# Reordered routing tail on the vector and scalar engines for the last token tile, with filler matmuls on the tensor engine around the routing table

A Trainium2 kernel in raw Bass, reviewed for correctness before it was run.

## The reference

~~~python
import jax, jax.numpy as jnp
from jax import lax
import numpy as np
D_MODEL = 1024
BATCH = 1
SEQ = 1024
DEPTH = 1
ATT_HEADS = 8
ATT_HEAD_DIM = 64
ATT_WIDTH = ATT_HEADS * ATT_HEAD_DIM
Q_BLOCK = 128
CONV_WIDTH = 512
CONV_TAPS = 31
SC_WIDTH = 512
SC_TAPS = 3
N_BRANCH = 3
_IN_SIZES = (ATT_WIDTH, ATT_WIDTH, ATT_WIDTH, ATT_HEADS,
             CONV_WIDTH, CONV_WIDTH, SC_WIDTH, SC_WIDTH, SC_WIDTH)
IN_COLS = sum(_IN_SIZES)
IN_SPLITS = [sum(_IN_SIZES[:i + 1]) for i in range(len(_IN_SIZES) - 1)]
N_EXPERTS = 32
N_GROUPS = 8
EXPERTS_PER_GROUP = N_EXPERTS // N_GROUPS
TOP_K = 2
EXPERT_FF = 512
DISPATCH_BLOCK = 256
DEEPNORM_ALPHA = (2 * DEPTH) ** 0.25
DEEPNORM_BETA = (8 * DEPTH) ** -0.25
LN_EPS = 1e-5
kernel_name = "fox_conformer_shortconv_grouped_moe_deepnorm"
def layer_norm(x, g, b):
    xf = x.astype(jnp.float32)
    mu = jnp.mean(xf, axis=-1, keepdims=True)
    xc = xf - mu
    var = jnp.mean(xc * xc, axis=-1, keepdims=True)
    y = xc * lax.rsqrt(var + LN_EPS) * g.astype(jnp.float32) + b.astype(jnp.float32)
    return y.astype(x.dtype)
def causal_depthwise_conv(x, w):
    taps, chans = w.shape
    return lax.conv_general_dilated(
        x, w[:, None, :].astype(x.dtype), window_strides=(1,),
        padding=((taps - 1, 0),), dimension_numbers=("NWC", "WIO", "NWC"),
        feature_group_count=chans)
def fox_attention(q, k, v, f_logit):
    B, S, H, Dh = q.shape
    scale = Dh ** -0.5
    c = jnp.cumsum(jax.nn.log_sigmoid(f_logit.astype(jnp.float32)), axis=1)
    c = jnp.transpose(c, (0, 2, 1))
    q = jnp.transpose(q, (0, 2, 1, 3))
    k = jnp.transpose(k, (0, 2, 1, 3))
    v = jnp.transpose(v, (0, 2, 1, 3))
    outs = []
    for i in range(S // Q_BLOCK):
        lo, hi = i * Q_BLOCK, (i + 1) * Q_BLOCK
        qb = q[:, :, lo:hi]
        kb = k[:, :, :hi]
        vb = v[:, :, :hi]
        s = jnp.einsum("bhqd,bhkd->bhqk", qb, kb).astype(jnp.float32) * scale
        s = s + c[:, :, lo:hi, None] - c[:, :, None, :hi]
        mask = (lo + jnp.arange(Q_BLOCK))[:, None] >= jnp.arange(hi)[None, :]
        s = jnp.where(mask, s, -jnp.inf)
        p = jax.nn.softmax(s, axis=-1).astype(vb.dtype)
        outs.append(jnp.einsum("bhqk,bhkd->bhqd", p, vb))
    o = jnp.concatenate(outs, axis=2)
    return jnp.transpose(o, (0, 2, 1, 3)).reshape(B, S, H * Dh)
def hybrid_mixer(x, w_in, b_forget, conv_w, conv_b, conv_ln_g, conv_ln_b, sc_w,
                 w_branch, w_gate, b_gate, w_out):
    B, S, _ = x.shape
    z = x @ w_in
    q, k, v, f, glu_a, glu_g, sc_b, sc_c, sc_h = jnp.split(z, IN_SPLITS, axis=-1)
    shp = (B, S, ATT_HEADS, ATT_HEAD_DIM)
    br_att = fox_attention(q.reshape(shp), k.reshape(shp), v.reshape(shp), f + b_forget)
    u = glu_a * jax.nn.sigmoid(glu_g)
    u = causal_depthwise_conv(u, conv_w) + conv_b
    br_conv = jax.nn.silu(layer_norm(u, conv_ln_g, conv_ln_b))
    br_sc = sc_b * causal_depthwise_conv(sc_c * sc_h, sc_w)
    merged = None
    for n, br in enumerate((br_att, br_conv, br_sc)):
        gate = jax.nn.sigmoid(x @ w_gate[n] + b_gate[n])
        term = gate * (br @ w_branch[n])
        merged = term if merged is None else merged + term
    return merged @ w_out
def grouped_moe(x, w_router, b_router, w_up, w_down):
    B, S, D = x.shape
    T = B * S
    M = DISPATCH_BLOCK
    xt = x.reshape(T, D)
    logits = (xt @ w_router).astype(jnp.float32) + b_router.astype(jnp.float32)
    probs = jax.nn.softmax(logits, axis=-1).reshape(T, N_GROUPS, EXPERTS_PER_GROUP)
    vals, idx = lax.top_k(probs, TOP_K)
    best = jnp.argmax(vals.sum(-1), axis=-1)
    sel_vals = jnp.take_along_axis(vals, best[:, None, None], axis=1)[:, 0]
    sel_idx = jnp.take_along_axis(idx, best[:, None, None], axis=1)[:, 0] \
        + best[:, None] * EXPERTS_PER_GROUP
    gates = sel_vals / jnp.sum(sel_vals, axis=-1, keepdims=True)
    A = T * TOP_K
    e_flat = sel_idx.reshape(A).astype(jnp.int32)
    g_flat = gates.reshape(A)
    tok_flat = jnp.arange(A, dtype=jnp.int32) // TOP_K
    order = jnp.argsort(e_flat)
    e_sorted = e_flat[order]
    counts = jnp.bincount(e_flat, length=N_EXPERTS).astype(jnp.int32)
    padded = (counts + M - 1) // M * M
    pad_end = jnp.cumsum(padded)
    pad_start = pad_end - padded
    start = jnp.cumsum(counts) - counts
    dest = pad_start[e_sorted] + jnp.arange(A, dtype=jnp.int32) - start[e_sorted]
    n_blocks = (A + N_EXPERTS * (M - 1) + M - 1) // M
    P = n_blocks * M
    slot_tok = jnp.full((P,), T, jnp.int32).at[dest].set(tok_flat[order])
    slot_gate = jnp.zeros((P,), jnp.float32).at[dest].set(g_flat[order])
    block_expert = jnp.minimum(
        jnp.searchsorted(pad_end, jnp.arange(n_blocks, dtype=jnp.int32) * M, side="right"),
        N_EXPERTS - 1)
    x_pad = jnp.concatenate([xt, jnp.zeros((1, D), xt.dtype)], axis=0)
    xs = x_pad[slot_tok].reshape(n_blocks, M, D)
    def expert_block(args):
        xb, e = args
        a, g = jnp.split(xb @ w_up[e], 2, axis=-1)
        return (jax.nn.silu(g) * a) @ w_down[e]
    ys = lax.map(expert_block, (xs, block_expert)).reshape(P, D)
    out = jax.ops.segment_sum(ys * slot_gate[:, None].astype(ys.dtype), slot_tok,
                              num_segments=T + 1)[:T]
    return out.reshape(B, S, D)
def setup_inputs(seed: int = 0) -> dict:
    key = jax.random.key(seed)
    ks = jax.random.split(key, 24)
    f32 = jnp.float32
    L, D = DEPTH, D_MODEL
    nrm = lambda k, shape: jax.random.normal(k, shape, f32)
    x = nrm(ks[0], (BATCH, SEQ, D))
    w_in = nrm(ks[1], (L, D, IN_COLS)) * D ** -0.5
    b_forget = 3.0 + 0.1 * nrm(ks[2], (L, ATT_HEADS))
    conv_w = nrm(ks[3], (L, CONV_TAPS, CONV_WIDTH)) * CONV_TAPS ** -0.5
    conv_b = 0.02 * nrm(ks[4], (L, CONV_WIDTH))
    conv_ln_g = 1.0 + 0.02 * nrm(ks[5], (L, CONV_WIDTH))
    conv_ln_b = 0.02 * nrm(ks[6], (L, CONV_WIDTH))
    sc_w = nrm(ks[7], (L, SC_TAPS, SC_WIDTH)) * SC_TAPS ** -0.5
    w_branch = nrm(ks[8], (L, N_BRANCH, ATT_WIDTH, D)) * (ATT_WIDTH ** -0.5 * DEEPNORM_BETA)
    w_gate = nrm(ks[9], (L, N_BRANCH, D, D)) * D ** -0.5
    b_gate = 0.02 * nrm(ks[10], (L, N_BRANCH, D))
    w_out = nrm(ks[11], (L, D, D)) * (D ** -0.5 * DEEPNORM_BETA)
    ln1_g = 1.0 + 0.02 * nrm(ks[12], (L, D))
    ln1_b = 0.02 * nrm(ks[13], (L, D))
    w_up = nrm(ks[14], (L, N_EXPERTS, D, 2 * EXPERT_FF)) * D ** -0.5
    w_down = nrm(ks[15], (L, N_EXPERTS, EXPERT_FF, D)) * (EXPERT_FF ** -0.5 * DEEPNORM_BETA)
    ln2_g = 1.0 + 0.02 * nrm(ks[16], (L, D))
    ln2_b = 0.02 * nrm(ks[17], (L, D))
    w_router = nrm(ks[18], (D, N_EXPERTS)) * D ** -0.5
    b_router = 0.01 * nrm(ks[19], (N_EXPERTS,))
    return {"x": x, "w_in": w_in, "b_forget": b_forget, "conv_w": conv_w,
            "conv_b": conv_b, "conv_ln_g": conv_ln_g, "conv_ln_b": conv_ln_b,
            "sc_w": sc_w, "w_branch": w_branch, "w_gate": w_gate, "b_gate": b_gate,
            "w_out": w_out, "ln1_g": ln1_g, "ln1_b": ln1_b, "w_up": w_up,
            "w_down": w_down, "ln2_g": ln2_g, "ln2_b": ln2_b,
            "w_router": w_router, "b_router": b_router}
def reference(x, w_in, b_forget, conv_w, conv_b, conv_ln_g, conv_ln_b, sc_w,
              w_branch, w_gate, b_gate, w_out, ln1_g, ln1_b, w_up, w_down,
              ln2_g, ln2_b, w_router, b_router):
    for l in range(DEPTH):
        h = hybrid_mixer(x, w_in[l], b_forget[l], conv_w[l], conv_b[l], conv_ln_g[l],
                         conv_ln_b[l], sc_w[l], w_branch[l], w_gate[l], b_gate[l], w_out[l])
        x = layer_norm(DEEPNORM_ALPHA * x + h, ln1_g[l], ln1_b[l])
        m = grouped_moe(x, w_router, b_router, w_up[l], w_down[l])
        x = layer_norm(DEEPNORM_ALPHA * x + m, ln2_g[l], ln2_b[l])
    return x
_drawn_inputs = setup_inputs
def setup_inputs(seed=0):
    import zlib
    import numpy as np
    out = dict(_drawn_inputs(seed))
    spreads = {}
    factors = {'b_forget': 34.808,
     'conv_b': 3.859,
     'conv_ln_g': 4.329,
     'conv_ln_b': 7.729,
     'b_gate': 5.446,
     'ln2_g': 8.203,
     'ln2_b': 8.23}
    for name, (base, spread) in spreads.items():
        noise = np.random.default_rng([zlib.crc32(name.encode()), seed]).standard_normal(out[name].shape)
        drawn = base * np.exp(spread * noise) if base else spread * noise
        out[name] = __import__('jax').numpy.asarray(drawn.astype(out[name].dtype))
    for name, factor in factors.items():
        out[name] = (out[name] * factor).astype(out[name].dtype)
    return out
~~~

## The kernel before

This version passed the check below.

Parts that the change does not touch are left out, as marked.

~~~python
import numpy as np
import concourse.bass as bass
from concourse import mybir
from contextlib import ExitStack
FP32 = mybir.dt.float32
FP32R = mybir.dt.float32r
BF16 = mybir.dt.bfloat16
I32 = mybir.dt.int32
ALU = mybir.AluOpType
ACT = mybir.ActivationFunctionType
AX = mybir.AxisListType
P = 128
SEQ = 1024
D = 1024
KT = D // P
TT = SEQ // P
HALF = 512
HEADS, DH = 8, 64
W = 512
CT = W // P
CTAPS, STAPS = 31, 3
NBR = 3
# ... lines 23 to 25 left out
KC = 4
RING = 4
ROW_CONVW = 0
ROW_SCW = CTAPS
ROW_CONVB = ROW_SCW + STAPS
ROW_LNG = ROW_CONVB + 1
ROW_LNB = ROW_LNG + 1
ROW_BGATE = ROW_LNB + 1
ROWS = ROW_BGATE + NBR * D // W
NE, NG, EPG, TOPK = 32, 8, 4, 2
FF = 512
NBLK = NE + (SEQ * TOPK) // P
NB1 = NBLK + 1
NO_TOK = 4 * SEQ
UPT, DNT = D // P, FF // P
XT = UPT + DNT
RSPL = 6
RING_KB = (80, 88, 96, 104, 144, 152, 160, 168, 176, 116, 192, 132, 124, 184, 64)
GRP = 2
NOV = NB1 - NE
RRAW = len(RING_KB)
STATIC = NE - 1
O_PIECE = 8
ALPHA = 2.0 ** 0.25
EPS = 1e-5
MASKED = -1e30
KB = 1024
PASSES = 3
CONV_LINKS = CTAPS + STAPS
LN_D = 5
KINDS = ("g", "a", "c", "h", "b", "q", "k", "v")
COL = dict(g=G0, a=A0, c=C0, h=H0, b=B0, q=Q0, k=K0, v=V0)
NCH = 2 * len(KINDS)
CB = CT * NCH
GT = 2 * KT
CC = CB + 2 * GT
STEPS = HEADS * TT
ORDER = (7, 0, 6, 1, 5, 2, 4, 3)
PAIRED = {2: 0, 3: 1, 6: 2, 7: 3}
AUG = DH + 4
STREAM = [("g", 0, 0), ("g", 0, 1), ("g", 1, 0), ("g", 1, 1), ("b", 0, 0)]
# ... lines 67 to 69 left out
CE = CC + len(STREAM)
POS = {_w: CC + _p for _p, _w in enumerate(STREAM)}
def program(nc, x, w_in, b_forget, conv_w, conv_b, conv_ln_g, conv_ln_b, sc_w,
# ... lines 73 to 78 left out
    def sem(name):
        return ctx.enter_context(nc.semaphore(name))
    with ctx:
        ctx.enter_context(nc.sbuf_tensor("whole_map", [P, 207 * KB // 4], FP32))
# ... lines 83 to 226 left out
        ps = ctx.enter_context(nc.psum_tensor("ps", [P, 8, HALF], FP32))
        forget_d = nc.dram_tensor("forget_d", [HEADS, 2, 4, SEQ], FP32, kind="Internal").ap()
        qkv_d = nc.dram_tensor("qkv_d", [3, W, SEQ], FP32, kind="Internal").ap()
        gates_d = nc.dram_tensor("gates_d", [GT, P, SEQ], FP32, kind="Internal").ap()
        conv_d = nc.dram_tensor("conv_d", [W, SEQ], FP32, kind="Internal").ap()
        sc_d = nc.dram_tensor("sc_d", [W, SEQ], FP32, kind="Internal").ap()
        x1_d = nc.dram_tensor("x1_d", [SEQ, D], FP32, kind="Internal").ap()
        z_d = nc.dram_tensor("z_d", [SEQ, D + 1], FP32, kind="Internal").ap()
# ... lines 235 to 288 left out
        RTURN = STATIC - raw_count(STATIC, 0)
# ... lines 290 to 480 left out
        def _(pool):
            nc.gpsimd.memset(ident[:], 0.0).then_inc(consts, 1)
            nc.gpsimd.memset(mask_b[:, 0:P], 0.0).then_inc(consts, 1)
            nc.gpsimd.memset(mask_b[:, P:2 * P], MASKED).then_inc(consts, 1)
# ... lines 485 to 489 left out
            pool.wait_ge(consts, 5)
            nc.gpsimd.tensor_copy(ident_b[:], ident[:]).then_inc(consts, 1)
            nc.gpsimd.memset(eps[:], EPS).then_inc(consts, 1)
            nc.gpsimd.memset(upad[:, 0:CTAPS - 1], 0.0).then_inc(pads, 1)
            nc.gpsimd.memset(hpad[:, 0:STAPS - 1], 0.0).then_inc(pads, 1)
            def store_qkv(i):
                done = first_out if i == 0 else qkv_out
                for s, ok in ((0, evac[1]), (1, evac[0]), (2, evac[1])):
                    pool.wait_ge(ok, i * (len(KINDS) // 2) + (4 if s == 0 else 5))
                    pool.dma_start(qkv_d[s, i * P:(i + 1) * P, :], qkv[:, s * CT + i, :]).then_inc(done, 16)
            def split_qk(h):
                u = h % 2
                pool.wait_ge(qk_h, 3 * h + 2)
                nc.gpsimd.tensor_tensor(k_two[u][DH:P, :], k_raw[DH:P, :], k_two[u][DH:P, :], ALU.subtract).then_inc(qk_l, 1)
                nc.gpsimd.tensor_tensor(q_low[u][0:DH, :], q_raw[0:DH, :], q_dup[u][0:DH, :], ALU.subtract).then_inc(qk_l, 1)
            def load_aug(h):
                if h >= 2:
                    pool.wait_ge(s_ok, TT * (h - 1))
                for s, dst in ((0, q_low[h % 2]), (1, k_aug[h % 2])):
                    pool.dma_start(dst[DH:AUG, :], forget_d[h, s]).then_inc(aug_in[h % 2], 16)
            def store_gate(m):
                pool.wait_ge(tanh_ok, 2 * m + 4)
                pool.dma_start(gates_d[m], gate_t[:, m % 2, :]).then_inc(gate_out[m % 2], 16)
            for i in range(CT):
                if i == 3:
                    pool.wait_ge(f_dve, 6)
                    for side, row, src in ((0, 0, f_hi), (0, 1, f_lo), (0, 2, fc), (0, 3, fc),
                                           (1, 0, fe), (1, 1, fe), (1, 2, f_hi), (1, 3, f_lo)):
                        pool.dma_start(forget_d[:, side, row, :], src[:]).then_inc(forget_out, 16)
                    pool.wait_ge(forget_out, 128)
                    load_aug(0)
# ... lines 521 to 554 left out
            pool.wait_ge(wo_l, KT)
            def steps(dst, pattern, base, channel_multiplier):
                nc.gpsimd.iota(dst, pattern, base=base, channel_multiplier=channel_multiplier,
                               allow_small_or_imprecise_dtypes=True).then_inc(r_const, 1)
            pool.wait_ge(merge_ok, NBR * KT)
            steps(gneg[:], [[-1, NG]], NG, 0)
# ... lines 561 to 572 left out
            with nc.gpsimd.Fori(0, TT) as t:
                pool.wait_ge(x1s_ok, t + 1)
                pool.sem_inc(passed, 1)
                pool.dma_start(z_d[bass.ds(t * P, P), 0:D], x1_scaled[:]).then_inc(z_init, 16)
                pool.dma_start(z_d[bass.ds(t * P, P), D:D + 1], x1_sum[:, bass.ds(t, 1)], allow_slow_non_contiguous=True).then_inc(z_init, 16)
            def gather(b):
                if isinstance(b, int):
# ... lines 580 to 610 left out
            pool.sem_inc(row_ok, NE - 4)
            pool.wait_ge(x1_out, 16 * TT)
            pool.wait_ge(xg_zero, 1)
            pool.wait_ge(r_done, 1)
# ... lines 615 to 631 left out
        def _(pe):
# ... lines 633 to 640 left out
            HALVES = ((0, 0, HALF), (1, HALF, 2 * HALF))
# ... lines 642 to 672 left out
            for i in range(CT):
                for c in range(NCH):
# ... lines 675 to 681 left out
                    if i == 0 and c == 7:
                        pe.wait_ge(wf_l, 1)
                        product(lambda h, n: ps[0:HEADS, 6 + h, :],
                                [(lambda k, w=w: w[:, k, :], lambda k, a, b, v=v: v[:, k, a:b])
                                 for w, v in ((wf_hi, xt_hi), (wf_hi, xt_lo), (wf_lo, xt_hi))],
                                range(KT), HALVES, True, (0, 1)).then_inc(f_mm, 1)
            def scores(n):
                head, r = n // TT, ORDER[n % TT]
# ... lines 690 to 704 left out
                nc.tensor.matmul(out[:, m0:nk], ident_b[:], mask_b[:, 0:nk - m0],
                                 start=False, stop=True).then_inc(s_ok, 1)
            def transpose_p(n):
                pe.wait_ge(norm_ok, n + 1)
# ... lines 709 to 773 left out
            def branch_mm(t):
# ... lines 775 to 786 left out
                product(lambda h, n: ps[:, b_bank(t) + h, :],
                        [(lambda k, w=w: w[:, c % RING, k, :], lambda k, a, b, v=v: v[:, k, a:b])
                         for w, v in ((w_hi, bh), (w_hi, bl), (w_lo, bh))],
                        range(CT), HALVES, True, (0, 1)).then_inc(w_used, 1)
            def ln_in(t):
                if t == 0:
# ... lines 793 to 839 left out
            def route_x(t):
                pe.wait_ge(x1_ok, t + 1)
                if t >= 1:
                    pe.wait_ge(rt_c, t)
                for k in range(KT):
                    last = nc.tensor.transpose(tiles(4)[:, k, :], x1[:, k * P:(k + 1) * P], ident[:])
                last.then_inc(rt_t1, 1)
            def route_y():
                pe.wait_ge(y1_ok, TT)
                pe.wait_ge(rt_c, TT - 1)
                for k in range(KT):
                    last = nc.tensor.transpose(tiles(4)[:, k, :], y1[:, k * P:(k + 1) * P], ident[:])
                    if k % KC == KC - 1:
                        last.then_inc(rt_t1, 1)
            def route_const():
                pe.wait_ge(y1_ok, TT - 1)
                pe.wait_ge(fold_ok, 1)
                nc.tensor.matmul(ps[:, 2, 0:2 * NE], ones_e[:, 0:1].to_broadcast([P, P]), wsum[:].rearrange("p c e -> p (c e)"), start=True, stop=False)
                nc.tensor.matmul(ps[:, 2, NE:2 * NE], one_f[:], b_rt[:], start=False, stop=True).then_inc(fold_ok, 1)
            def route_last():
                for k in range(KT):
                    if k % KC == 0:
                        pe.wait_ge(rt_c, TT + k // KC)
                    last = nc.tensor.matmul(ps[:, 3, 0:NE], x1t[:, k, :], w_gain[:, k, :], start=k == 0, stop=k == KT - 1)
                last.then_inc(rt_mm, 1)
            def route_mm(t):
                pe.wait_ge(rt_c, t + 1)
# ... lines 867 to 872 left out
                for k in range(KT):
                    last = nc.tensor.matmul(lg, x1t[:, k, :], w_rt[:, k, :], start=False, stop=k == KT - 1)
                last.then_inc(rt_mm, 1)
            def route_rank(g, bank=7):
                pe.wait_ge(r_sel, g + 1)
                rank = ps[:, bank, 0:GRP * NE]
                nc.tensor.matmul(rank, tri_b[:], sel_b[:, g * GRP:(g + 1) * GRP, :].rearrange("p t e -> p (t e)"), start=True, stop=False)
                nc.tensor.matmul(rank, one_b[:], prev_b[:, g * GRP:(g + 1) * GRP, :].rearrange("p t e -> p (t e)"),
                                 start=False, stop=True).then_inc(r_cnt, 1)
            def route_table(g):
                pe.wait_ge(r_vals, g + 1)
# ... lines 884 to 886 left out
                                                vals[:, g, k, t].rearrange("p c e -> p (c e)"),
                                                start=g + k + t == 0, stop=g == TT // GRP - 1 and k == TOPK - 1 and t == GRP - 1)
                return last
            SPLIT = 6
            project(0, 0, KT)
            pe.wait_ge(par6_in, 96)
            for t in range(1, TT):
                if t in (4, 6):
                    project(t, 0, 3)
                    route_rank(t // 2 - 2)
                    project(t, 3, SPLIT)
                else:
                    project(t, 0, SPLIT)
                route_x(t - 1)
                if t == TT - 1:
                    route_const()
                project(t, SPLIT, KT)
                route_mm(t - 1)
            route_y()
            route_rank(2)
            route_last()
            pe.wait_ge(r_vals, 3)
            for g in range(3):
                route_table(g)
            route_rank(3, 5)
            route_table(3).then_inc(r_tab, 1)
            def overflow_mm(i):
                pe.wait_ge(o_vals, i + 1)
                nc.tensor.matmul(ps[:, 7, 10 * NE:10 * NE + 2 * NOV], by_rank_o[:, i % 2], vals_o[:, i % 2].rearrange("p c b -> p (c b)"),
                                 start=i == 0, stop=i == TOPK * TT - 1).then_inc(o_tab, 1)
            def weights(n, s0, stat, s, banks, nk):
                pe.wait_ge(e_all, n + 1)
                sh, sl = stat
                for m, (st, w) in enumerate(((sh, e_hi), (sh, e_lo), (sl, e_hi))):
                    for h in range(2):
                        last = nc.tensor.matmul(ps[:, banks + h, :], st[:, s, :], w[:, s0 % RSPL, h * HALF:(h + 1) * HALF],
                                                start=s == 0 and m == 0, stop=s == nk - 1 and m == PASSES - 1)
                last.then_inc(e_used, 1)
            def transpose_x(b):
                pe.wait_ge(xg_in, 16 * (b + 1))
                for k in range(KT):
                    last = nc.tensor.transpose(tiles(4)[:, k, :], xg[:, k * P:(k + 1) * P], ident[:])
                last.then_inc(tx_ok, 1)
            def transpose_h(b):
                pe.wait_ge(hid_ok, b + 1)
                for k in range(DNT):
                    last = nc.tensor.transpose(ps[:, 6, k * P:(k + 1) * P], hid[:, k * P:(k + 1) * P], ident[:])
                last.then_inc(th_ok, 1)
            def expert_step(b):
                pe.wait_ge(xe_l, b + 1)
                pe.wait_ge(hid_ok, b)
                for s in range(XT):
                    if s == UPT // 2:
                        transpose_h(b - 1)
                    if s == UPT:
                        transpose_x(b + 1)
                        pe.wait_ge(ht_l, b)
                        pe.wait_ge(ye_ok, b)
                    if s < UPT:
                        weights(item(b, s), UPT + s, (xe_hi, xe_lo), s, 0, UPT)
                    else:
                        weights(item(b, s), UPT + s, (ht_hi, ht_lo), s - UPT, 2, DNT)
            transpose_x(0)
            pe.wait_ge(r_done, 2)
            nc.tensor.matmul(ps[:, 7, 8 * NE:9 * NE], one_b[:], prev_b[:, TT, :], start=True, stop=True).then_inc(o_tab, 1)
            pe.wait_ge(xe_l, 1)
            for s in range(UPT):
                weights(s, s, (xe_hi, xe_lo), s, 0, UPT)
            transpose_x(1)
            for b in range(1, STATIC):
                expert_step(b)
                if O_PIECE < b <= O_PIECE + TOPK * TT:
                    overflow_mm(b - O_PIECE - 1)
            pe.wait_ge(r_done, 3)
            last_b = nc.tensor.value_load(last_i[0:1, 0:1], min_val=NE - 1, max_val=NBLK - 1)
            with nc.tensor.Fori(STATIC, last_b + 1) as b:
                expert_step(b)
            transpose_h(last_b)
            pe.wait_ge(ht_l, last_b + 1)
            for s in range(DNT):
                weights(item(last_b + 1, s), UPT + s, (ht_hi, ht_lo), s, 0, DNT)
        @block.scalar
        def _(act):
# ... lines 970 to 993 left out
            def forget(part):
# ... lines 995 to 1000 left out
                elif part == 2:
                    act.wait_ge(f_act, 2)
                    nc.scalar.activation(fc[:], fe[:], ACT.Exp, scale=-1.0).then_inc(f_act, 1)
                else:
                    act.wait_ge(f_act, 3)
# ... lines 1006 to 1115 left out
            for p, (kind, j, half) in enumerate(STREAM):
# ... lines 1117 to 1128 left out
                if j == 1:
                    act.wait_ge(ln_stats, 2 * TT)
                    act.wait_ge(consts, 7)
                    nc.scalar.activation(rstd3[:], aggr3[:, :, 1:2].rearrange("p t a -> p (t a)"), ACT.Sqrt, bias=eps[:]).then_inc(std3, 1)
                if j in (3, 4):
                    for t in range(4 * (j - 3), 4 * (j - 3) + 4):
# ... lines 1135 to 1149 left out
            def split_ms(t, k0=0, k1=KT):
                if t >= 2:
                    act.wait_ge(y_mm, t - 1)
                nc.scalar.activation(ms_hi[t % 2][:, k0:k1], merged[:, k0:k1, t * P:(t + 1) * P], ACT.Copy, scale=0.5).then_inc(ms_h, 1)
            def norm6(t):
                act.wait_ge(ln6, LN_D * t + 3)
                nc.scalar.activation(stat[:, 0, 14:15], stat[:, 0, 13:14], ACT.Sqrt, bias=eps[:]).then_inc(std6, 1)
            def copy_x1t(t):
                act.wait_ge(rt_t1, t + 1)
                if t >= 1:
                    act.wait_ge(rt_mm, t)
                nc.scalar.activation(x1t[:], tiles(4), ACT.Copy).then_inc(rt_c, 1)
            act.wait_ge(merge_ok, NBR * KT - KC)
# ... lines 1163 to 1165 left out
            split_ms(1)
            def exponent(t, src):
                nc.scalar.activation(e_p[:, t % GRP].rearrange("p g e -> p (g e)"), src, ACT.Exp,
                                     bias=top[:, 0, t % GRP:t % GRP + 1]).then_inc(r_exp, 1)
            def scale_x1(t):
                if t >= 1:
                    act.wait_ge(z_init, 32 * t)
                act.wait_ge(x1_ok, t + 1)
                nc.scalar.activation(x1_scaled[:], x1[:], ACT.Copy, scale=ALPHA, accum_out=x1_sum[:, t:t + 1]).then_inc(x1s_ok, 1)
            for t in range(TT - 1):
                norm6(t)
                if t + 2 < TT:
                    split_ms(t + 2)
                if t in (2, 4, 6):
                    act.wait_ge(r_max, t // 2)
                    for u in range(GRP):
                        exponent(t - 2 + u, ps[:, 6, u * NE:(u + 1) * NE])
                copy_x1t(t)
                scale_x1(t)
            act.wait_ge(fold_ok, 2)
            nc.scalar.activation(fold[:].rearrange("p c e -> p (c e)"), ps[:, 2, 0:2 * NE], ACT.Copy).then_inc(fold_ok, 1)
            act.wait_ge(rt_mm, TT - 1)
            for i in range(2):
                act.wait_ge(rt_t1, TT + i)
                nc.scalar.activation(x1t[:, i * KC:(i + 1) * KC], tiles(4 + i, 1), ACT.Copy).then_inc(rt_c, 1)
            act.wait_ge(r_max, 4)
            exponent(TT - 2, ps[:, 6, 0:NE])
            norm6(TT - 1)
            nc.scalar.activation(stat[:, 1, 0:1], eps[:], ACT.Exp)
            act.wait_ge(r_max, 5)
            exponent(TT - 1, lg_last[:])
            scale_x1(TT - 1)
            def split_first(s):
                act.wait_ge(eraw_in[s // 2], 16)
                act.wait_ge(e_used, s + 1)
                nc.scalar.activation(e_hi[:, s % RSPL, :], e_raw[s // 2][:, s % 2, :], ACT.Copy).then_inc(e_h, 1)
            def split(b, s, count=None):
                r = raw_slot(b, s)
                act.wait_ge(eraw_in[r], 16 * (raw_count(b, s) if count is None else count))
                act.wait_ge(e_used, item(b, s) + 1)
                nc.scalar.activation(e_hi[:, (UPT + s) % RSPL, :], e_raw[r][:, s % 2, :], ACT.Copy).then_inc(e_h, 1)
            def split_x(b):
                act.wait_ge(tx_ok, b + 2)
                nc.scalar.activation(xe_hi[:], tiles(4), ACT.Copy).then_inc(xe_h, 1)
            def silu(b, n_up):
                act.wait_ge(e_used, n_up + RSPL)
                nc.scalar.activation(sil[:], ps[:, 1, :], ACT.Silu).then_inc(sil_ok, 1)
# ... lines 1213 to 1253 left out
            for t in range(TT):
                st = zst[:, t, :]
                act.wait_ge(tile_in[t], 32)
                nc.scalar.activation(st[:, 1:2], zin[:, t, D:D + 1], ACT.Copy, scale=-1.0 / D).then_inc(z_mean, 1)
                act.wait_ge(z_mean, t + 1)
                nc.scalar.activation(zsq[:], zin[:, t, 0:D], ACT.Square, bias=st[:, 1:2], accum_out=st[:, 2:3]).then_inc(z_var, 1)
                act.wait_ge(z_var, t + 1)
                nc.scalar.activation(st[:, 3:4], st[:, 2:3], ACT.Sqrt, scale=1.0 / D, bias=eps[:]).then_inc(std9, 1)
        @block.vector
        def _(dve):
# ... lines 1264 to 1283 left out
            def split_x_in(t):
                dve.wait_ge(xt_h, t + 1)
                rows_ = slice(t * P, (t + 1) * P)
                nc.vector.tensor_tensor(xt_lo[:, :, rows_], tiles(x_bank(t)), xt_hi[:, :, rows_], ALU.subtract).then_inc(xt_l, 1)
            def columns():
                dve.wait_ge(wf_h, 1)
                nc.vector.tensor_tensor(wf_lo[:], wf_raw[:], wf_hi[:], ALU.subtract).then_inc(wf_l, 1)
                dve.wait_ge(cols_t, 1)
                nc.vector.tensor_copy(cols[:], ps[:, 4, 0:CT * ROWS].rearrange("p (j r) -> p r j", j=CT)).then_inc(cols_ok, 1)
                dve.wait_ge(cols_ok, 1)
                nc.vector.tensor_scalar(cols[:, ROW_BGATE:ROWS, :], cols[:, ROW_BGATE:ROWS, :], 0.5, None, ALU.mult).then_inc(cols_ok, 1)
                dve.wait_ge(pads, 2)
            def take_out(i, tile, link):
                kind, b = KINDS[tile], 2 * (tile % 2)
                if kind not in "ahb":
# ... lines 1299 to 1314 left out
            def split_w(c):
                dve.wait_ge(hi_ok, c + 1)
                nc.vector.tensor_tensor(w_lo[:, c % RING], w_raw[:, c % RING], w_hi[:, c % RING], ALU.subtract).then_inc(lo_ok, 1)
            f_link = Chain(f_dve)
            def forget(part):
# ... lines 1320 to 1357 left out
            def maximum(n):
                dve.wait_ge(s_ok, n + 1)
                nc.vector.tensor_reduce(rmax[:, n % 2:n % 2 + 1], s_bank(n)[:, 0:ntiles(ORDER[n % TT]) * P], AX.X, ALU.max,
                                        negate=True).then_inc(max_ok, 1)
            def normalize(n):
                dve.wait_ge(exp_ok, n + 1)
                nc.vector.reciprocal(rinv[:, n % 2:n % 2 + 1], rsum[:, n % 2:n % 2 + 1]).then_inc(inv_ok, 1)
                dve.wait_ge(inv_ok, n + 1)
                cut = prob[n % 2][:, 0:ntiles(ORDER[n % TT]) * P]
                nc.vector.tensor_scalar(cut, cut, rinv[:, n % 2:n % 2 + 1], None, ALU.mult).then_inc(norm_ok, 1)
            def split_pt(n):
                r = ORDER[n % TT]
                dve.wait_ge(pt_h, n + 1)
                cut = (slice(None), slice(0, ntiles(r)), slice((r % 2) * P, (r % 2 + 1) * P))
                nc.vector.tensor_tensor(pt_lo[n % 2][cut], tiles(4)[:, 0:ntiles(r), :], pt_hi[n % 2][cut], ALU.subtract).then_inc(pt_l, 1)
            def split_v(i, half):
                dve.wait_ge(v_h, 2 * i + 2 - half)
                rows_ = slice(half * KC, (half + 1) * KC)
                nc.vector.tensor_tensor(v_two[:, rows_, 1:3, :], tiles(4)[:, KC:2 * KC, :].rearrange("p k (u d) -> p k u d", d=DH),
                                        v_two[:, rows_, 0:4:3, :], ALU.subtract).then_inc(v_l, 1)
            def output(n):
                head, r, j = n // TT, ORDER[n % TT], attended(n)
# ... lines 1380 to 1400 left out
            def split_wo(k):
                dve.wait_ge(wo_h, k + 1)
                nc.vector.tensor_tensor(wo_lo[:, k, :], wo_raw[:, k % 3, :], wo_hi[:, k, :], ALU.subtract).then_inc(wo_l, 1)
            def merge(t):
                dve.wait_ge(w_used, POS["b", t, 0] + 1 + RING)
                gate, dst = gate_s[t % 2], merged[:, t % KT, :]
                if t < KT:
                    dve.wait_ge(gate_ok, t + 1)
                    if t == 0:
                        for u in range(2):
                            dve.wait_ge(gate_out[u], 16 * GT // 2)
                    nc.vector.scalar_tensor_tensor(dst, gate[:], 1.0, flat(b_bank(t)), ALU.add, ALU.mult).then_inc(merge_ok, 1)
                else:
                    dve.wait_ge(gate_in[t % 2], 16 * ((t - KT) // 2 + 1))
                    nc.vector.scalar_tensor_tensor(gate[:], gate[:], 1.0, flat(b_bank(t)), ALU.add, ALU.mult).then_inc(merge_chain, 1)
                    dve.wait_ge(merge_chain, t - KT + 1)
                    nc.vector.tensor_tensor(dst, dst, gate[:], ALU.add).then_inc(merge_ok, 1)
            def split_ms(t, halves=(0, KC)):
                dve.wait_ge(ms_h, t + 2 if halves[-1] else 1)
                for k in halves:
                    nc.vector.scalar_tensor_tensor(ms_lo[t % 2][:, k:k + KC], merged[:, k:k + KC, t * P:(t + 1) * P], 0.5,
                                                   ms_hi[t % 2][:, k:k + KC], ALU.mult, ALU.subtract).then_inc(ms_l, 1)
            split_w(CC + 2)
            split_w(CC + 3)
# ... lines 1425 to 1427 left out
            for k in range(CT):
                dve.wait_ge(br_h, k + 1)
                nc.vector.tensor_tensor(br_lo[:, k], o_att[:, k], br_hi[:, k], ALU.subtract).then_inc(br_l, 1)
            link = Chain(ln_dve)
            for p, (kind, j, half) in enumerate(STREAM):
# ... lines 1433 to 1444 left out
                if j == 1:
                    dve.wait_ge(ln_stats, TT)
                    for t in range(TT):
                        nc.vector.bn_aggr(aggr3[:, t, :], stat3[:, t, 0:6]).then_inc(ln_stats, 1)
                    dve.wait_ge(std3, 1)
                    link(nc.vector.reciprocal(rstd3[:], rstd3[:]))
                    for t in range(TT):
                        nc.vector.tensor_scalar(yln[:, t, :], yln[:, t, :], aggr3[:, t, 0:1], rstd3[:, t:t + 1],
                                                ALU.subtract, ALU.mult).then_inc(ln_dve, 1)
                if j == 5:
                    for k in range(CT):
                        dve.wait_ge(br_h, CT + k + 1)
                        nc.vector.tensor_tensor(cv_lo[:, k], conv[:, k], cv_hi[:, k], ALU.subtract).then_inc(br_l, 1)
                if KT <= j < 2 * KT:
                    split_wo(j - KT)
                if j == NBR * KT - 2:
                    split_ms(0, (0,))
                if KT + 2 <= j < KT + 2 + CT:
                    k = j - KT - 2
                    dve.wait_ge(br_h, 2 * CT + k + 1)
                    nc.vector.tensor_tensor(br_lo[:, k], sc_raw[:, k], br_hi[:, k], ALU.subtract).then_inc(br_l, 1)
            def centre(src, dst, st, gain, link, std, count):
                link(nc.vector.bn_stats(st[:, 0:6], src[:, 0:HALF]))
                nc.vector.bn_stats(st[:, 6:12], src[:, HALF:D]).then_inc(link.s, 1)
                link.wait()
                dve.sem_inc(passed, 1)
                link(nc.vector.bn_aggr(st[:, 12:14], st[:, 0:12]))
                link(nc.vector.scalar_tensor_tensor(dst, src, st[:, 12:13], gain, ALU.subtract, ALU.mult))
                dve.wait_ge(std, count)
                link(nc.vector.reciprocal(st[:, 14:15], st[:, 14:15]))
            def residual(t):
                dve.wait_ge(y_mm, t + 1)
                dve.wait_ge(xres_in[t % 2], 16 * (t // 2 + 1))
                nc.vector.scalar_tensor_tensor(y1[:], x_res[t % 2][:], ALPHA, flat(2 - 2 * (t % 2)), ALU.mult, ALU.add).then_inc(y1_ok, 1)
                dve.wait_ge(y1_ok, t + 1)
            def norm6(t):
                link = Chain(ln6, LN_D * t)
                if t == TT - 1:
                    dve.wait_ge(rt_mm, t)
                    nc.vector.tensor_reduce(top[:, 0, 0:1], ps[:, 6, 0:NE], AX.X, ALU.max, negate=True).then_inc(r_max, 1)
                    dve.wait_ge(rt_t1, t)
                    dve.wait_ge(x1_out, 16 * t)
                    dve.wait_ge(x1s_ok, t)
                centred = x1 if t == TT - 1 else y1
                centre(y1[:], centred[:], stat[:, 0, :], lng1[:], link, std6, t + 1)
                assert link.n == LN_D
                if 0 < t < TT - 1:
                    dve.wait_ge(rt_t1, t)
                    dve.wait_ge(x1_out, 16 * t)
                    dve.wait_ge(x1s_ok, t)
                nc.vector.scalar_tensor_tensor(x1[:], centred[:], stat[:, 0, 14:15], lnb1[:], ALU.mult, ALU.add).then_inc(x1_ok, 1)
            V = nc.vector
            route = Chain(r_chain)
            go, wait_all = route.go, route.join
            def wide(v, n):
                return v.unsqueeze(len(v.shape)).to_broadcast(list(v.shape) + [n])
            def both(v):
                return v.unsqueeze(1).to_broadcast([P, TOPK] + list(v.shape)[1:])
            def maximum_of(t0, t1, src):
                V.tensor_reduce(top[:, 0, t0:t1], src, AX.X, ALU.max, negate=True).then_inc(r_max, 1)
            def logits_last():
                dve.wait_ge(rt_mm, TT)
                dve.wait_ge(fold_ok, 3)
                route(V.scalar_tensor_tensor(lg_last[:], fold[:, 0], stat[:, 0, 12:13], ps[:, 3, 0:NE], ALU.mult, ALU.add))
                route(V.scalar_tensor_tensor(lg_last[:], lg_last[:], stat[:, 0, 14:15], fold[:, 1], ALU.mult, ALU.add))
                maximum_of(1, 2, lg_last[:])
            def logits_max(g):
                if g == 0:
                    dve.wait_ge(r_const, 11)
                dve.wait_ge(rt_mm, (g + 1) * GRP)
                maximum_of(0, GRP, ps[:, 6, 0:GRP * NE].rearrange("p (t e) -> p t e", e=NE))
            def select(g):
# ... lines 1517 to 1557 left out
                go(V.tensor_tensor(vals[:, g, :, :, 0, :], flat_oh(ts), wide(both(tokm[:, ts]), NE), ALU.mult))
                route(V.tensor_tensor(v4[:], oh4[:], both(e4[:]), ALU.mult))
                route(V.tensor_reduce(v_k[:], v4[:], AX.X, ALU.add))
                route(V.tensor_tensor(top[:, 3, :], v_k[:, 0], v_k[:, 1], ALU.add))
                route(V.reciprocal(top[:, 4, :], top[:, 3, :]))
                route(V.tensor_tensor(gates[:, :, ts], v_k[:], both(top[:, 4, :]), ALU.mult))
                route(V.tensor_tensor(vals[:, g, :, :, 1, :], flat_oh(ts), wide(gates[:, :, ts], NE), ALU.mult))
            def ranks(g):
                ts = slice(g * GRP, (g + 1) * GRP)
                dve.wait_ge(r_cnt, g + 1)
                route(V.tensor_tensor(r_tmp[:], flat_oh(ts), both(ps[:, 5 if g == 3 else 7, 0:GRP * NE].rearrange("p (t e) -> p t e", e=NE)), ALU.mult))
                route(V.tensor_reduce(rank_k[:, :, ts], r_tmp[:], AX.X, ALU.add))
                route(V.tensor_tensor(by_rank[:, g], iota_p[:].unsqueeze(1).unsqueeze(1).to_broadcast([P, TOPK, GRP, P]),
                                      wide(rank_k[:, :, ts], P), ALU.is_equal))
                dve.sem_inc(r_vals, 1)
            split_ms(0, (KC,))
            dve.wait_ge(par6_in, 96)
            split_ms(1)
            for t in range(TT):
                residual(t)
                norm6(t)
                if t + 2 < TT:
                    split_ms(t + 2)
                if t == 4:
                    ranks(0)
                if t in (2, 4, 6):
                    logits_max(t // 2 - 1)
                    select(t // 2 - 1)
                if t in (3, 5, 6):
                    values(t // 2 - 1)
                if t == 5:
                    ranks(1)
                if t == 5:
                    dve.wait_ge(par6_in, 96)
                    route(V.tensor_tensor(w_gain[:], w_rt[:], wide(bcol[:], NE), ALU.mult))
                    route(V.tensor_reduce(wsum[:, 1], w_gain[:].rearrange("p k e -> p e k"), AX.X, ALU.add))
                    route(V.tensor_tensor(w_gain[:], w_rt[:], wide(gcol[:], NE), ALU.mult))
                    V.tensor_reduce(wsum[:, 0], w_gain[:].rearrange("p k e -> p e k"), AX.X, ALU.add, negate=True).then_inc(fold_ok, 1)
            ranks(2)
            logits_last()
            select(3)
            values(3)
            ranks(3)
            dve.wait_ge(r_tab, 1)
            tab = ps[:, 7, 4 * NE:6 * NE].rearrange("p (c b) -> p c b", c=2)
            route(V.tensor_scalar(tok_tab[:, 0:NE], tab[:, 0, :], float(NO_TOK), None, ALU.add))
            dve.sem_inc(r_done, 1)
            route(V.tensor_copy(gate_tab[:, 0:NE], tab[:, 1, :]))
            dve.sem_inc(r_done, 1)
            count, extra, upto, base_e = (ev[:, j, :] for j in range(4))
            def overflow(part):
                if part == 0:
                    dve.wait_ge(o_tab, 1)
                    route(V.tensor_scalar(cnt_i[:], ps[:, 7, 8 * NE:9 * NE], float(P - 1), None, ALU.add))
                    route(V.tensor_scalar(cnt_i[:], cnt_i[:], P.bit_length() - 1, None, ALU.arith_shift_right))
                elif part == 1:
                    route(V.tensor_copy(count, cnt_i[:]))
                    route(V.tensor_scalar(extra, count, -1.0, 0.0, ALU.add, ALU.max))
                    route(V.tensor_tensor_scan(upto, ones_e[:], extra, 0.0, ALU.mult, ALU.add))
# ... lines 1617 to 1652 left out
            def split_first(s):
                dve.wait_ge(e_h, s + 1)
                nc.vector.tensor_tensor(e_lo[:, s % RSPL, :], e_raw[s // 2][:, s % 2, :], e_hi[:, s % RSPL, :], ALU.subtract).then_inc(e_all, 1)
            def split(b, s):
                dve.wait_ge(e_h, item(b, s) + 1)
                sp_ = (UPT + s) % RSPL
                nc.vector.tensor_tensor(e_lo[:, sp_, :], e_raw[raw_slot(b, s)][:, s % 2, :], e_hi[:, sp_, :], ALU.subtract).then_inc(e_all, 1)
            def split_x(b):
                dve.wait_ge(xe_h, b + 1)
                nc.vector.tensor_tensor(xe_lo[:], tiles(4), xe_hi[:], ALU.subtract).then_inc(xe_l, 1)
            def hidden(b):
                dve.wait_ge(sil_ok, b + 1)
                nc.vector.tensor_tensor(hid[:], ps[:, 0, :], sil[:], ALU.mult).then_inc(hid_ok, 1)
            def split_h(b):
                dve.wait_ge(ht_h, b + 1)
                nc.vector.tensor_tensor(ht_lo[:], tiles(6, 1), ht_hi[:], ALU.subtract).then_inc(ht_l, 1)
            for s in range(4):
                split_first(s)
# ... lines 1671 to 1701 left out
            for t in range(TT + 1):
# ... lines 1703 to 1708 left out
                dve.wait_ge(std9, t)
                nc.vector.reciprocal(st[:, 4:5], st[:, 3:4]).then_inc(ln9, 1)
                dve.wait_ge(ln9, 2 * t + (t < TT))
                nc.vector.scalar_tensor_tensor(z, z, st[:, 4:5], lnb2[:], ALU.mult, ALU.add).then_inc(out_ok, 1)
_INS = ["x", "w_in", "b_forget", "conv_w", "conv_b", "conv_ln_g", "conv_ln_b", "sc_w", "w_branch", "w_gate",
        "b_gate", "w_out", "ln1_g", "ln1_b", "w_up", "w_down", "ln2_g", "ln2_b", "w_router", "b_router"]
def kernel(**inputs):
# ... lines 1716 to 1719 left out
    args = [nc.dram_tensor(n, a.shape, mybir.dt.from_np(a.dtype), kind="ExternalInput").ap() for n, a in arrays.items()]
    out = nc.dram_tensor("out_0", (1, SEQ, D), FP32, kind="ExternalOutput").ap()
# ... lines 1722 to 1724 left out
~~~

## The change

The change shortens the serial stretch between the last mixer tile and the first expert block. On the vector engine, the last tile's layer norm is split: its moments come first, `ranks(2)` fills the wait for the square root, and the last logits are finished before the final `x1` write. The scalar engine loads the Sqrt table early with a dummy call and does the last `norm6` before any Exp work. The tensor engine runs throwaway matmuls into PSUM bank 2 while it would otherwise idle, so that its clock does not drop before the expert matmuls.

~~~diff
--- before.py
+++ after.py
@@ -901,15 +901,20 @@
                 if t == TT - 1:
                     route_const()
                 project(t, SPLIT, KT)
                 route_mm(t - 1)
+            def keep_busy(n):
+                for _ in range(n):
+                    nc.tensor.matmul(ps[:, 2, :], ident[:], iota_p[:].unsqueeze(1).to_broadcast([P, KC, P]), start=True, stop=True)
             route_y()
             route_rank(2)
             route_last()
             pe.wait_ge(r_vals, 3)
             for g in range(3):
                 route_table(g)
             route_rank(3, 5)
+            pe.wait_ge(fold_ok, 3)
+            keep_busy(3)
             route_table(3).then_inc(r_tab, 1)
             def overflow_mm(i):
                 pe.wait_ge(o_vals, i + 1)
                 nc.tensor.matmul(ps[:, 7, 10 * NE:10 * NE + 2 * NOV], by_rank_o[:, i % 2], vals_o[:, i % 2].rearrange("p c b -> p (c b)"),
@@ -945,9 +950,11 @@
                     if s < UPT:
                         weights(item(b, s), UPT + s, (xe_hi, xe_lo), s, 0, UPT)
                     else:
                         weights(item(b, s), UPT + s, (ht_hi, ht_lo), s - UPT, 2, DNT)
+            keep_busy(4)
             transpose_x(0)
+            keep_busy(2)
             pe.wait_ge(r_done, 2)
             nc.tensor.matmul(ps[:, 7, 8 * NE:9 * NE], one_b[:], prev_b[:, TT, :], start=True, stop=True).then_inc(o_tab, 1)
             pe.wait_ge(xe_l, 1)
             for s in range(UPT):
@@ -1183,16 +1190,17 @@
                 copy_x1t(t)
                 scale_x1(t)
             act.wait_ge(fold_ok, 2)
             nc.scalar.activation(fold[:].rearrange("p c e -> p (c e)"), ps[:, 2, 0:2 * NE], ACT.Copy).then_inc(fold_ok, 1)
+            nc.scalar.activation(stat[:, 1, 0:1], eps[:], ACT.Sqrt)
             act.wait_ge(rt_mm, TT - 1)
             for i in range(2):
                 act.wait_ge(rt_t1, TT + i)
                 nc.scalar.activation(x1t[:, i * KC:(i + 1) * KC], tiles(4 + i, 1), ACT.Copy).then_inc(rt_c, 1)
+            norm6(TT - 1)
+            nc.scalar.activation(stat[:, 1, 0:1], eps[:], ACT.Exp)
             act.wait_ge(r_max, 4)
             exponent(TT - 2, ps[:, 6, 0:NE])
-            norm6(TT - 1)
-            nc.scalar.activation(stat[:, 1, 0:1], eps[:], ACT.Exp)
             act.wait_ge(r_max, 5)
             exponent(TT - 1, lg_last[:])
             scale_x1(TT - 1)
             def split_first(s):
@@ -1462,14 +1470,16 @@
                 if KT + 2 <= j < KT + 2 + CT:
                     k = j - KT - 2
                     dve.wait_ge(br_h, 2 * CT + k + 1)
                     nc.vector.tensor_tensor(br_lo[:, k], sc_raw[:, k], br_hi[:, k], ALU.subtract).then_inc(br_l, 1)
-            def centre(src, dst, st, gain, link, std, count):
+            def moments(src, st, link):
                 link(nc.vector.bn_stats(st[:, 0:6], src[:, 0:HALF]))
                 nc.vector.bn_stats(st[:, 6:12], src[:, HALF:D]).then_inc(link.s, 1)
                 link.wait()
                 dve.sem_inc(passed, 1)
                 link(nc.vector.bn_aggr(st[:, 12:14], st[:, 0:12]))
+            def centre(src, dst, st, gain, link, std, count):
+                moments(src, st, link)
                 link(nc.vector.scalar_tensor_tensor(dst, src, st[:, 12:13], gain, ALU.subtract, ALU.mult))
                 dve.wait_ge(std, count)
                 link(nc.vector.reciprocal(st[:, 14:15], st[:, 14:15]))
             def residual(t):
@@ -1478,22 +1488,15 @@
                 nc.vector.scalar_tensor_tensor(y1[:], x_res[t % 2][:], ALPHA, flat(2 - 2 * (t % 2)), ALU.mult, ALU.add).then_inc(y1_ok, 1)
                 dve.wait_ge(y1_ok, t + 1)
             def norm6(t):
                 link = Chain(ln6, LN_D * t)
-                if t == TT - 1:
-                    dve.wait_ge(rt_mm, t)
-                    nc.vector.tensor_reduce(top[:, 0, 0:1], ps[:, 6, 0:NE], AX.X, ALU.max, negate=True).then_inc(r_max, 1)
+                centre(y1[:], y1[:], stat[:, 0, :], lng1[:], link, std6, t + 1)
+                assert link.n == LN_D
+                if t > 0:
                     dve.wait_ge(rt_t1, t)
                     dve.wait_ge(x1_out, 16 * t)
                     dve.wait_ge(x1s_ok, t)
-                centred = x1 if t == TT - 1 else y1
-                centre(y1[:], centred[:], stat[:, 0, :], lng1[:], link, std6, t + 1)
-                assert link.n == LN_D
-                if 0 < t < TT - 1:
-                    dve.wait_ge(rt_t1, t)
-                    dve.wait_ge(x1_out, 16 * t)
-                    dve.wait_ge(x1s_ok, t)
-                nc.vector.scalar_tensor_tensor(x1[:], centred[:], stat[:, 0, 14:15], lnb1[:], ALU.mult, ALU.add).then_inc(x1_ok, 1)
+                nc.vector.scalar_tensor_tensor(x1[:], y1[:], stat[:, 0, 14:15], lnb1[:], ALU.mult, ALU.add).then_inc(x1_ok, 1)
             V = nc.vector
             route = Chain(r_chain)
             go, wait_all = route.go, route.join
             def wide(v, n):
@@ -1572,9 +1575,9 @@
                 dve.sem_inc(r_vals, 1)
             split_ms(0, (KC,))
             dve.wait_ge(par6_in, 96)
             split_ms(1)
-            for t in range(TT):
+            for t in range(TT - 1):
                 residual(t)
                 norm6(t)
                 if t + 2 < TT:
                     split_ms(t + 2)
@@ -1592,10 +1595,22 @@
                     route(V.tensor_tensor(w_gain[:], w_rt[:], wide(bcol[:], NE), ALU.mult))
                     route(V.tensor_reduce(wsum[:, 1], w_gain[:].rearrange("p k e -> p e k"), AX.X, ALU.add))
                     route(V.tensor_tensor(w_gain[:], w_rt[:], wide(gcol[:], NE), ALU.mult))
                     V.tensor_reduce(wsum[:, 0], w_gain[:].rearrange("p k e -> p e k"), AX.X, ALU.add, negate=True).then_inc(fold_ok, 1)
+            residual(TT - 1)
+            link = Chain(ln6, LN_D * (TT - 1))
+            moments(y1, stat[:, 0, :], link)
+            dve.wait_ge(rt_mm, TT - 1)
+            maximum_of(0, 1, ps[:, 6, 0:NE])
             ranks(2)
+            for ok, n in ((rt_t1, TT - 1), (x1_out, 16 * (TT - 1)), (x1s_ok, TT - 1)):
+                dve.wait_ge(ok, n)
+            link(V.scalar_tensor_tensor(x1[:], y1[:], stat[:, 0, 12:13], lng1[:], ALU.subtract, ALU.mult))
+            dve.wait_ge(std6, TT)
+            link(V.reciprocal(stat[:, 0, 14:15], stat[:, 0, 14:15]))
+            assert link.n == LN_D
             logits_last()
+            V.scalar_tensor_tensor(x1[:], x1[:], stat[:, 0, 14:15], lnb1[:], ALU.mult, ALU.add).then_inc(x1_ok, 1)
             select(3)
             values(3)
             ranks(3)
             dve.wait_ge(r_tab, 1)
~~~

## The check

The check is the build for the chip, then a run in the instruction-level simulator with its race detector on. The run must end, and the outputs must be finite and agree with the reference within bounds. The ways it can end:

A. it passes
B. a data race: two accesses to the same memory (SBUF, PSUM or DRAM) that nothing orders, a PSUM bank conflict among them
C. a semaphore race: a wait that different increments can meet, or an increment or clear that is not ordered with a wait and can change what the wait sees
D. deadlock or hang: instructions wait on each other for ever, whether the build finds the cycle, the simulator stops, or the run times out
E. NaN or inf turns up in an output or on the way
F. wrong values: finite, but they differ from the reference by more than the check allows
G. a read of memory that was never written or still holds another tile's data, or an access out of bounds
H. the build refuses the kernel: no space, an operand or instruction that the hardware rules do not allow, or a check of the builder such as low-precision accumulation
I. the chip stops the program with an error

## The review, before the run

**Bank 2 under `keep_busy`.**
- `residual(6)` reads `flat(2)`, banks 2 and 3. `route_const` waits `y1_ok` 7 before it writes bank 2.
- ACT reads that result into `fold` and raises `fold_ok` to 3. The new `pe.wait_ge(fold_ok, 3)` stands before the first filler.
- The steps of `fold_ok` are DVE 1, PE 2, ACT 3. Each waits for the one before, so no other increment can meet the wait.
- Meanwhile `route_last` and `logits_last` use bank 3, `ranks(3)` bank 5, and the open table group bank 7. `start=True` in bank 2 cannot clear their bits.
- The next real use of bank 2 is the down product. It follows in PE order and opens with `start=s == 0 and m == 0`. Filler output is never read.

**Filler operands.**
- `ident` stays live, since `transpose_x` needs it.
- `iota_p` is written by Pool. DVE waits `r_const` 11 in `logits_max(0)`, and PE then waits `r_vals` 3, so the write is ordered before the read.
- The names suggest fp32: bf16 constants carry `_b`, and `iota_p` does not. The moving operand has 4·128 = 512 columns, one bank.
- The output is written as 2-D and the moving operand as 3-D. Element counts agree, but a strict shape check would refuse it.
- The later fillers run after `ranks(3)`, so `iota_p` must not be overlaid by then. The overflow path builds `by_rank_o` later and plausibly needs it too. The allocation is not shown.

**DVE counts.**
- `moments` gives 3 `ln6` steps (two `bn_stats`, one `bn_aggr`). Centring is 4 and the reciprocal 5, so `assert link.n == LN_D` holds.
- ACT's `norm6(7)` waits 5·7+3 = 38, which `moments` reaches.
- `r_max` gets 3 increments from `logits_max`, the fourth from `maximum_of(0, 1, …)` and the fifth from `logits_last`. ACT waits 4 and then 5.
- The shortened loop drops only t=7, which matched no other branch.

**Hazards on `x1` and `y1`.**
- PE reads `y1` in `route_y`, so centring goes into `x1`, as before.
- The loop over `rt_t1` 7, `x1_out` 112 and `x1s_ok` 7 stands before that write. The final in-place write follows the `link` waits and raises `x1_ok` to 8.
- `logits_last` reads the mean and the finished reciprocal from `stat`, which nothing changes in between.

**Deadlock.**
- DVE `ranks(2)` needs `r_cnt` 3 from `route_rank(2)`, which follows `route_y`. That needs `y1_ok` 8 and `rt_c` 7, both already reached.
- ACT copies both halves of `x1t`, then needs `ln6` 38, which DVE reaches before `ranks(2)`.
- `route_last` needs `rt_c` 9. `logits_last` needs `rt_mm` 8. `exponent(7)` needs `r_max` 5. `select(3)` follows.
- `scale_x1(7)` needs `x1_ok` 8, which DVE raises before `select(3)`. No cycle.

**ACT reorder.**
- `exponent(6)` now follows `norm6(7)`. Bank 6 is not rewritten until `transpose_h`, and `top[:, 0, 0:1]` is not written again before it is read. `maximum_of(1, 2, …)` takes the other column.
- ACT's write of `stat[:, 0, 14:15]` follows its own wait for `x1_ok` 7, so the previous tile's read is finished.

**Least trusted.**
- The dummy Sqrt and the dummy Exp both write `stat[:, 1, 0:1]` on ACT, with no semaphore between them. Nobody reads it, and the Trainium skill's PSUM page describes ScalarE's queue as strict FIFO, with three other activations in between. It fails only if the detector demands a wait for write-after-write on one engine.
- A second doubt: the final `x1` write now follows `r_max` 5, and centring follows `r_vals` 3. A hidden load that reuses `y1`, `lng1` or `lnb1` behind those counts would race. `x1_ok` is the natural gate and still covers every such read.

**Numerics.** The formulas are unchanged, and `Sqrt(eps)` is finite.

Chances: A 73%, B 11%, C 1%, D 3%, E 1%, F 2%, G 3%, H 5%, I 1%.

Forecast: A.

## The result

The version failed with a data race.

~~~text
RaceCondition: Single-core race (core 0)
WRITE(stat_98) without proper synchronization with prior op WRITE(stat_98) which is Activation instruction #500, but this WRITE is only synchronized with Activation instructions through #497.
Prior Instruction I-12042 : ACT Activation out=[dt.float32@stat_98_set+16:[[32, 128], [1, 1]]] in=[dt.float32@eps_99_set:[[1, 128], [1, 1]], 0, 1, 0] func=ActivationFunctionType.Sqrt 
Current Instruction I-12050 : ACT Activation out=[dt.float32@stat_98_set+16:[[32, 128], [1, 1]]] in=[dt.float32@eps_99_set:[[1, 128], [1, 1]], 0, 1, 0] func=ActivationFunctionType.Exp 
~~~

## The repair

A later version passed the same check. Against the failing version:

~~~diff
--- before.py
+++ after.py
@@ -907,19 +907,19 @@
                     nc.tensor.matmul(ps[:, 2, :], ident[:], iota_p[:].unsqueeze(1).to_broadcast([P, KC, P]), start=True, stop=True)
             route_y()
             route_rank(2)
             route_last()
             pe.wait_ge(r_vals, 3)
             for g in range(3):
                 route_table(g)
             route_rank(3, 5)
             pe.wait_ge(fold_ok, 3)
-            keep_busy(3)
+            keep_busy(1)
             route_table(3).then_inc(r_tab, 1)
             def overflow_mm(i):
                 pe.wait_ge(o_vals, i + 1)
                 nc.tensor.matmul(ps[:, 7, 10 * NE:10 * NE + 2 * NOV], by_rank_o[:, i % 2], vals_o[:, i % 2].rearrange("p c b -> p (c b)"),
                                  start=i == 0, stop=i == TOPK * TT - 1).then_inc(o_tab, 1)
             def weights(n, s0, stat, s, banks, nk):
                 pe.wait_ge(e_all, n + 1)
                 sh, sl = stat
                 for m, (st, w) in enumerate(((sh, e_hi), (sh, e_lo), (sl, e_hi))):
@@ -945,19 +945,19 @@
                         transpose_h(b - 1)
                     if s == UPT:
                         transpose_x(b + 1)
                         pe.wait_ge(ht_l, b)
                         pe.wait_ge(ye_ok, b)
                     if s < UPT:
                         weights(item(b, s), UPT + s, (xe_hi, xe_lo), s, 0, UPT)
                     else:
                         weights(item(b, s), UPT + s, (ht_hi, ht_lo), s - UPT, 2, DNT)
-            keep_busy(4)
+            keep_busy(3)
             transpose_x(0)
             keep_busy(2)
             pe.wait_ge(r_done, 2)
             nc.tensor.matmul(ps[:, 7, 8 * NE:9 * NE], one_b[:], prev_b[:, TT, :], start=True, stop=True).then_inc(o_tab, 1)
             pe.wait_ge(xe_l, 1)
             for s in range(UPT):
                 weights(s, s, (xe_hi, xe_lo), s, 0, UPT)
             transpose_x(1)
             for b in range(1, STATIC):
@@ -1185,19 +1185,19 @@
                     split_ms(t + 2)
                 if t in (2, 4, 6):
                     act.wait_ge(r_max, t // 2)
                     for u in range(GRP):
                         exponent(t - 2 + u, ps[:, 6, u * NE:(u + 1) * NE])
                 copy_x1t(t)
                 scale_x1(t)
             act.wait_ge(fold_ok, 2)
             nc.scalar.activation(fold[:].rearrange("p c e -> p (c e)"), ps[:, 2, 0:2 * NE], ACT.Copy).then_inc(fold_ok, 1)
-            nc.scalar.activation(stat[:, 1, 0:1], eps[:], ACT.Sqrt)
+            nc.scalar.activation(stat[:, 1, 1:2], eps[:], ACT.Sqrt)
             act.wait_ge(rt_mm, TT - 1)
             for i in range(2):
                 act.wait_ge(rt_t1, TT + i)
                 nc.scalar.activation(x1t[:, i * KC:(i + 1) * KC], tiles(4 + i, 1), ACT.Copy).then_inc(rt_c, 1)
             norm6(TT - 1)
             nc.scalar.activation(stat[:, 1, 0:1], eps[:], ACT.Exp)
             act.wait_ge(r_max, 4)
             exponent(TT - 2, ps[:, 6, 0:NE])
             act.wait_ge(r_max, 5)
~~~

## Which parts matter

Each of these was run through the same check:

- only the part of the repair at lines 916 to 916 (from `keep_busy(3)`) of the failing version: failed with a data race, as before
- only the part of the repair at lines 954 to 954 (from `keep_busy(4)`) of the failing version: failed with a data race, as before
- only the part of the repair at lines 1194 to 1194 (from `nc.scalar.activation(stat[:, 1, 0:1], eps[:], ACT.Sqrt)`) of the failing version: passed the check

## Why

**The fault.** The change adds a second throwaway activation that writes the same word as the existing one, with nothing that orders the two. The new line is `nc.scalar.activation(stat[:, 1, 0:1], eps[:], ACT.Sqrt)`. The older line, still placed directly after `norm6(TT - 1)`, is `nc.scalar.activation(stat[:, 1, 0:1], eps[:], ACT.Exp)`. Both write `stat[:, 1, 0:1]`, which the tool prints as `stat_98_set+16`, and the functions `Sqrt` and `Exp` in the message identify the pair. Before the change, of the lines shown, only the `Exp` wrote that word.

**Why nothing orders them.** Neither call carries a `then_inc`, so no wait can refer to the dummy `Sqrt` directly. With no explicit drain on ACT between the two, it could be covered only by a wait whose chain leads back to something ACT finished after it. In code order, ACT does the following between the two writes:

- `act.wait_ge(rt_mm, TT - 1)`, a count of 7. `route_mm(6)` raises it after `pe.wait_ge(rt_c, t + 1)`, so it proves `copy_x1t(6)` and nothing later.
- `act.wait_ge(rt_t1, TT + i)`, counts 8 and 9. `route_y` raises both after `pe.wait_ge(rt_c, TT - 1)`, which again proves `copy_x1t(6)`.
- `norm6(TT - 1)`, which waits for `ln6` 38. DVE raises it in `moments`, before its waits for `x1s_ok` 7, `std6` 8 and `fold_ok` 3.

In the lines shown, none of these chains passes through an ACT result later than `copy_x1t(6)`. The first increments by activations after the dummy `Sqrt` are `rt_c` 8 and 9 and `std6` 8. In the lines shown, their effects first return to ACT through `r_max` 5, which is waited for after the `Exp`.

**The numbers in the message.** Counted one per activation call, the `Sqrt` at #500 puts the `fold` copy at #499, `scale_x1(6)` at #498 and `copy_x1t(6)` at #497. That agrees with "only synchronized with Activation instructions through #497". The numbering rule is inferred; the message does not state it. I-12042 and I-12050 are eight apart, which is the distance if the four waits, two copies, the `Sqrt` of `norm6` and the `Exp` are each counted.

The activations in between show the contrast. `norm6` rewrites `stat[:, 0, 14:15]` on ACT for each tile, but DVE waits on `std6`, steps `ln6`, and ACT waits on `ln6` before the next write.

**The repair.** The cure is the single line that becomes `nc.scalar.activation(stat[:, 1, 1:2], eps[:], ACT.Sqrt)`. Run alone, it passed the check. It adds no ordering. It removes the overlap, so no order between the two dummy writes is needed, and this is a real cure rather than a silenced check.

The two `keep_busy` changes, 3 to 1 and 4 to 3, have nothing to do with the fault. Each was run alone and failed with a data race, as before. They change only how many filler matmuls are issued.

Placing the dummy `Exp` after `act.wait_ge(r_max, 5)` should also give an order, since `r_max` 5 follows `rt_mm` 8 and hence `rt_c` 9. That is not run, and it would come after `exponent(TT - 2, …)`, so it would no longer be an early load.

**Not settled.** The lines left out could hold other uses of row 1 of `stat`. The passing run shows only that none of them races with the new column.

## On a chip

Harm is unlikely, and in the lines shown only the checker objects: no line shown reads `stat[:, 1, 0:1]`, so whichever write lands last makes no difference. This rests on the code; the Trainium skill's page on VectorE does show that queue order on one engine is not a fence for data, so the same pattern on a word that is read could matter. No chip run is shown.

## The review in hindsight

The review named the right pair and chose A. Under "Least trusted" it says both dummies write `stat[:, 1, 0:1]` "with no semaphore between them", and then discounts this with strict FIFO and "three other activations in between". The condition it stated, "It fails only if the detector demands a wait for write-after-write on one engine," was right and was met; the step that went wrong was to treat it as unlikely.

It raised the question whether the detector takes in-order issue as ordering, left it unanswered, and forecast as if it does. The kernel gives hints that it does not rely on queue order: `act.wait_ge(z_mean, t + 1)` stands between two consecutive ACT instructions, and `pool.wait_ge(consts, 5)` stands before a Pool copy of Pool's own output.

The three intervening activations were counted but not traced. Following `rt_mm` 7, `rt_t1` 8 and 9 and `ln6` 38 back through PE and DVE would have shown that none reaches past `copy_x1t(6)`. With the dummy `Sqrt` lacking a `then_inc`, that left the pair unordered.

The rest of the review's semaphore counts are not contradicted by the repair's runs.

## What to carry to other kernels

When an added warm-up or table-load instruction writes a scratch word, check whether another such instruction already writes it, even on the same engine and even if nobody reads it. In this simulator's race detector, issue order did not order these two writes on ACT, although the `keep_busy` matmuls, which rewrite one PSUM bank on the tensor engine with no semaphore between them, passed. Trace the waits between them and look for one that leads back to an increment made by the first write or by a later compute instruction of its engine (one on a `sem_inc` or nop is no completion signal by itself), or give each dummy a word that nothing else uses; a separate word was enough for the check here.
